# A change to a kernel

A Trainium2 kernel in Tile for eight cores. Each change is traced through the code before it is run; then its result is given, and at the end why.

## The inputs

From the reference program:

~~~python
D_MODEL = 1024
BATCH = 1
SEQ = 512
DEPTH = 1
HEAD_DIM = 64
SB_HEADS = 8
SW_HEADS = 8
SW_KV_HEADS = 2
SW_GROUP = SW_HEADS // SW_KV_HEADS
WINDOW = 128
BLOCK = 128
D_FF = 4 * D_MODEL
PLE_DIM = 256
N_BUCKETS = 32
MAX_DISTANCE = 128
EPS = 1e-6
SB_W = SB_HEADS * HEAD_DIM
SW_QW = SW_HEADS * HEAD_DIM
SW_KVW = SW_KV_HEADS * HEAD_DIM
IN_COLS = 3 * SB_W + SW_QW + 2 * SW_KVW + 2 * D_MODEL
kernel_name = "stick_breaking_swa_sink_hybrid_block"
_first_inputs = setup_float32
_narrow_inputs = setup_float32
_drawn_inputs = setup_float32
def setup_float32(seed: int = 0) -> dict:
    key = jax.random.key(0)
    ks = jax.random.split(key, 20)
    f32 = jnp.float32
    def nrm(k, shape, fan_in):
        return jax.random.normal(k, shape, f32) * (fan_in ** -0.5)
    return {
        "x": jax.random.normal(ks[0], (BATCH, SEQ, D_MODEL), f32),
        "p": jax.random.normal(ks[1], (DEPTH, BATCH, SEQ, PLE_DIM), f32),
        "w_in": nrm(ks[2], (DEPTH, D_MODEL, IN_COLS), D_MODEL),
        "w_up_a": nrm(ks[3], (DEPTH, SB_W, D_MODEL), SB_W),
        "w_up_b": nrm(ks[4], (DEPTH, SW_QW, D_MODEL), SW_QW),
        "w_o": nrm(ks[5], (DEPTH, D_MODEL, D_MODEL), D_MODEL),
        "w_ff1": nrm(ks[6], (DEPTH, D_MODEL, D_FF), D_MODEL),
        "w_ff2": nrm(ks[7], (DEPTH, D_FF, D_MODEL), D_FF),
        "w_pe": nrm(ks[8], (DEPTH, PLE_DIM, D_MODEL), PLE_DIM),
        "w_pg": nrm(ks[9], (DEPTH, D_MODEL, D_MODEL), D_MODEL),
        "g_mix": 1.0 + 0.01 * jax.random.normal(ks[10], (DEPTH, D_MODEL), f32),
        "g_mlp": 1.0 + 0.01 * jax.random.normal(ks[11], (DEPTH, D_MODEL), f32),
        "g_pe": 1.0 + 0.01 * jax.random.normal(ks[12], (DEPTH, D_MODEL), f32),
        "g_final": 1.0 + 0.01 * jax.random.normal(ks[13], (D_MODEL,), f32),
        "sinks": 0.5 * jax.random.normal(ks[14], (DEPTH, SW_HEADS), f32),
        "rel_bias": 0.5 * jax.random.normal(ks[15], (N_BUCKETS, SW_HEADS), f32),
    }
def setup_float32(seed=0):
    import zlib
    import numpy as np
    out = dict(_first_inputs(seed))
    spreads = {}
    factors = {}
    for name, (base, spread) in spreads.items():
        noise = np.random.default_rng([zlib.crc32(name.encode()), seed]).standard_normal(out[name].shape)
        drawn = base * np.exp(spread * noise) if base else spread * noise
        out[name] = __import__('jax').numpy.asarray(drawn.astype(out[name].dtype))
    for name, factor in factors.items():
        out[name] = (out[name] * factor).astype(out[name].dtype)
    return out
def setup_float32(seed=0):
    out = dict(_narrow_inputs(seed))
    wider = {'g_mix': 12.0, 'g_mlp': 7.61, 'g_pe': 12.0, 'g_final': 6.2, 'sinks': 12.0}
    for name, times in wider.items():
        mean = out[name].mean()
        out[name] = (mean + times * (out[name] - mean)).astype(out[name].dtype)
    return out
def setup_float32(seed=0):
    import zlib
    import numpy as np
    out = dict(_drawn_inputs(seed))
    spreads = {}
    factors = {'g_pe': 3.916}
    for name, (base, spread) in spreads.items():
        noise = np.random.default_rng([zlib.crc32(name.encode()), seed]).standard_normal(out[name].shape)
        drawn = base * np.exp(spread * noise) if base else spread * noise
        out[name] = __import__('jax').numpy.asarray(drawn.astype(out[name].dtype))
    for name, factor in factors.items():
        out[name] = (out[name] * factor).astype(out[name].dtype)
    return out
def setup_inputs():
    return {k: jnp.asarray(v).astype(jnp.bfloat16) for k, v in setup_float32(0).items()}
~~~

## The kernel

This version passes the check below. Lines that stand in the diff are not repeated here, as marked.

~~~python
import math
import numpy as np
import ml_dtypes
from concourse import mybir
import concourse.bass as bass
from concourse.replica_groups import get_cc_xor_peer_info
BF = mybir.dt.bfloat16
F32 = mybir.dt.float32
ACT = mybir.ActivationFunctionType
ALU = mybir.AluOpType
ALLC = ("core_a", "core_b", "hbm")
NEG = -1e30
EPS = 1e-6
def input_shard_spec():
    return {
        "p": (None, None, ALLC, None),
        "w_ff1": (None, None, ALLC),
        "w_ff2": (None, ALLC, None),
        "sinks": (None, ALLC),
        "rel_bias": (None, ALLC),
    }
def _bucket_table():
    d = np.arange(128)
    df = np.maximum(d, 1).astype(np.float32)
    large = 16 + (np.log(df / np.float32(16)) / np.float32(math.log(8.0)) * np.float32(16)).astype(np.int32)
# ... lines 26 to 54 stand in the diff
        tc.sbuf_pool(name="sb", bufs=1) as sb,
        tc.tile_pool(name="dr", bufs=1, space=bass.MemoryType.DRAM) as dr,
        tc.psum_pool(name="psA", bufs=8) as psp,
    ):
        def ps(shape, dt=F32, nm="ps"):
            return psp.tile(shape, dt, name=nm, tag="bank")
        g_send = sb.tile([128, 8, 2, 64], BF, name="g_send")
        g_recv = sb.tile([128, 8, 2, 64], BF, name="g_recv")
        o_send = sb.tile([128, 8, 64], BF, name="o_send")
        o_recv = sb.tile([128, 8, 64], BF, name="o_recv")
        NAG = 2
        h_send = [sb.tile([128, 4, 64], BF, name=f"h_send{j}") for j in range(NAG)]
        h_recv = [sb.tile([128, 8, 4, 64], BF, name=f"h_recv{j}") for j in range(NAG)]
        NRS = 4
# ... lines 69 to 107 stand in the diff
            nc.sync.dma_start(out=wqk[:, :, 192:256], in_=w_in[:, :, bass.ds(grp * 64 + 2048, 64)])
            nc.sync.dma_start(out=wv[:, :, 0:64], in_=w_in[:, :, bass.ds(pid * 64 + 1024, 64)])
            nc.sync.dma_start(out=wv[:, :, 64:128], in_=w_in[:, :, bass.ds(grp * 64 + 2176, 64)])
            nc.sync.dma_start(out=wg[:], in_=w_in[:, :, bass.ds(pid * 256 + 2304, 256)])
            xo = sb.tile([64, 1024], BF, name="xo")
            nc.sync.dma_start(out=xo[:], in_=x_in[bass.ds(pid * 64, 64), :])
            wab = sb.tile([128, 8, 1024], BF, name="wab")
            nc.sync.dma_start(out=wab[0:64], in_=ins["w_up_a"][0].rearrange("(h d) n -> d h n", d=64))
            nc.sync.dma_start(out=wab[64:128], in_=ins["w_up_b"][0].rearrange("(h d) n -> d h n", d=64))
# ... lines 117 to 135 stand in the diff
            nc.gpsimd.memset(hm[:], -0.5)
            onef = sb.tile([64, 128], F32, name="onef")
            nc.gpsimd.memset(onef[:], 1.0)
            def rsqrt_col(dst, ss, n, tagn):
# ... lines 140 to 188 stand in the diff
            base = gvd[:, 0:384]
            toe = bass.AP(tensor=base.tensor, offset=base.offset + 1, ap=[[1, 128], [1, 256]])
            nc.scalar.dma_start(out=bias[:], in_=toe)
            skp = ps([128, 1], nm="skp")
# ... lines 193 to 199 stand in the diff
                nc.tensor.matmul(zp[:], kT[0:64, s * 128:(s + 1) * 128], qT[0:64, s * 128:512], start=True, stop=False, skip_group_check=True)
                nc.tensor.matmul(zp[:, 0:128], ident, msk, start=False, stop=True, skip_group_check=True)
                z.append(zp)
            sc = [ps([128, 2, 256], nm=f"sc{j}") for j in range(2)]
# ... lines 204 to 219 stand in the diff
            nc.vector.reduce_max(mx[:, 0:1], sc[0][:, 0, 128:256], axis=mybir.AxisListType.X)
            nc.vector.reduce_max(mx[:, 1:2], sc[0][:, 1, :], axis=mybir.AxisListType.X)
# ... lines 222 to 245 stand in the diff
            pr = sb.tile([128, 4, 256], BF, name="pr")
            ptp = ps([128, 8, 128], BF, nm="ptp")
            for n in range(4):
                lo = 128 if n == 0 else 0
                nc.vector.tensor_scalar(pr[:, n, lo:256], e[:, n, lo:256], rd[:, n:n + 1], None, ALU.mult)
                for b in range(lo // 128, 2):
# ... lines 252 to 289 stand in the diff
            t1 = sb.tile([128, 512], BF, name="t1")
            t2 = sb.tile([128, 512], BF, name="t2")
            gf = g_recv[:].rearrange("p r m f -> p (r m f)")
            for hf in range(2):
                for m in range(hf * 4, hf * 4 + 4):
                    for h in range(8):
                        nc.tensor.matmul(ya[:, m * 64:(m + 1) * 64], wab[0:64, h, m * 128:(m + 1) * 128], o_recv[0:64, h, :], start=(h == 0), stop=(h == 7), skip_group_check=True)
                        nc.tensor.matmul(yb[:, m * 64:(m + 1) * 64], wab[64:128, h, m * 128:(m + 1) * 128], o_recv[64:128, h, :], start=(h == 0), stop=(h == 7), skip_group_check=True)
            for hf in range(2):
                c = slice(hf * 256, hf * 256 + 256)
                c2 = slice(512 + hf * 256, 512 + hf * 256 + 256)
                nc.vector.scalar_tensor_tensor(t1[:, c], gf[:, c], 1.0, ya[:, c], ALU.add, ALU.mult)
                nc.vector.scalar_tensor_tensor(t2[:, c], gf[:, c2], 1.0, yb[:, c], ALU.add, ALU.mult)
                nc.vector.tensor_tensor(mg[:, c], t1[:, c], t2[:, c], ALU.add)
            x1 = sb.tile([128, 8, 64], F32, name="x1")
            x1f = x1[:].rearrange("p a b -> p (a b)")
            for hf in range(2):
                xp = ps([128, 256], nm="xp")
                for m in range(4):
                    mm = hf * 4 + m
                    for k in range(8):
# ... lines 311 to 319 stand in the diff
            for k in range(8):
                nc.tensor.matmul(ssb[:], ones[:], sq1[:, k * 64:(k + 1) * 64], start=(k == 0), stop=(k == 7))
            rr = sb.tile([128, 64], F32, name="rr")
            nc.vector.tensor_scalar(rr[:], ssb[:], 1.0 / 1024, EPS, ALU.mult, ALU.add)
            nc.vector.reciprocal(rr[:], rr[:])
            hp = [ps([128, 512], nm=f"hp{m}") for m in range(4)]
            hid = [sb.tile([128, 512], BF, name=f"hid{m}") for m in range(4)]
            rl = [sb.tile([128, 512], BF, name=f"rl{m}") for m in range(4)]
            for k in range(4):
                for m in range(4):
                    nc.tensor.matmul(hp[m][:], wf1[:, k, m * 128:(m + 1) * 128], h_recv[0][:, :, k, :], start=(k == 0), stop=False, skip_group_check=True)
            for m in range(4):
                for k in range(4, 8):
                    nc.tensor.matmul(hp[m][:], wf1[:, k, m * 128:(m + 1) * 128], h_recv[1][:, :, k - 4, :], start=False, stop=(k == 7), skip_group_check=True)
                nc.scalar.activation(rl[m][:], hp[m][:], ACT.Relu)
                nc.vector.tensor_tensor(hid[m][:], rl[m][:], rl[m][:], ALU.mult)
            for j in range(NRS):
                for mm in range(2):
                    md = j * 2 + mm
                    fp = ps([128, 512], nm="fp")
                    for k in range(4):
                        nc.tensor.matmul(fp[:], wf2[:, k, md * 128:(md + 1) * 128], hid[k][:], start=(k == 0), stop=(k == 3))
                    src = fp[:].rearrange("p (a b) -> p a b", b=64)
                    if mm == 0:
                        nc.vector.tensor_copy(r_send[j][:, :, mm, :], src)
                    else:
# ... lines 346 to 351 stand in the diff
            sq2 = sb.tile([128, 8, 64], BF, name="sq2")
            tmp = sb.tile([128, 8, 64], F32, name="tmp")
            for j in range(NRS):
                xr = ps([128, 2, 64], nm="xr")
                for r in range(8):
                    nc.tensor.matmul(xr[:], ident, r_recv[j][:, r], start=(r == 0), stop=(r == 7))
# ... lines 358 to 376 stand in the diff
            lgs = sb.tile([128, 8, 64], F32, name="lgs")
            th = sb.tile([128, 8, 64], F32, name="th")
            for hf in range(2):
                lg = ps([128, 4, 64], nm="lg")
                for m in range(4):
# ... lines 382 to 393 stand in the diff
                nc.tensor.matmul(ss3[:], sq3[:, k, :], ones[:, 0:1], start=(k == 0), stop=(k == 7))
            r4 = sb.tile([64, 1], F32, name="r4")
            rsqrt_col(r4[:], ss3[:], 64, "d")
            yn = ps([64, 8, 128], BF, nm="yn")
            for k in range(8):
                nc.tensor.transpose(yn[:, k, :], yb16[:, k, :], ident)
# ... lines 400 to 414 stand in the diff
~~~

## The check

Each version is built for the chip and then run in the instruction-level simulator with its race detector on. The run must end, and the outputs must be finite and agree with the reference within bounds. A version can fail by a data race, a semaphore race, a deadlock, NaN or inf, wrong values, a read of memory that it has not written, or a refusal by the build. The simulator fills memory that was never written with NaN and refuses most reads of bytes that still belong to an earlier tile. Tile gives a tile its slot at its first write; tiles of one tag take their slots in the order in which the code first writes them, while other ready work may be reordered; a deadlock over slots is found when the kernel is built.

## Change 1, to the kernel above

~~~diff
--- before.py
+++ after.py
@@ -26,29 +26,27 @@
     large = np.minimum(large, 31)
     return np.where(d < 16, d, large)
 def _consts():
-    c = np.zeros((128, 640), np.float32)
+    c = np.zeros((128, 1024), np.float32)
     i = np.arange(128)
     c[:, 0:128] = np.eye(128)
     c[:, 128:256] = np.eye(128)[::-1]
     c[:, 256:384] = -(i[:, None] >= i[None, :]).astype(np.float32)
     c[:, 384:512] = -1.0
     c[:, 512:640] = np.where(i[:, None] < i[None, :], 0.0, NEG)
-    oh = np.zeros((32, 384), np.float32)
-    mk = np.full((1, 384), NEG, np.float32)
+    oh = c[0:32, 640:1024]
+    mk = c[32:33, 640:1024]
+    mk[:] = NEG
     b = _bucket_table()
     for u in range(129, 257):
         oh[b[256 - u], u] = 1.0
         mk[0, u] = 0.0
-    return c, oh, mk
+    return c
 def kernel(tc, ins, outs):
     nc = tc.nc
     G = [list(range(8))]
-    cst, oh, mk = _consts()
+    cst = _consts()
     bf16 = ml_dtypes.bfloat16
     cst_d = nc.inline_tensor(cst.astype(bf16))
-    oh_d = nc.inline_tensor(oh.astype(bf16))
-    mk_d = nc.inline_tensor(mk.astype(np.float32))
-    id_d = nc.inline_tensor(np.eye(64, dtype=np.float32))
     x_in = ins["x"][0]
     w_in = ins["w_in"][0].rearrange("(k p) n -> p k n", p=128)
     with (
@@ -69,39 +67,45 @@
         r_send = [sb.tile([128, 8, 2, 64], BF, name=f"r_send{j}") for j in range(NRS)]
         r_recv = [sb.tile([128, 8, 2, 64], BF, name=f"r_recv{j}") for j in range(NRS)]
         f_send = sb.tile([64, 1024], BF, name="f_send")
-        f_recv = sb.tile([64, 8, 1024], BF, name="f_recv")
+        f_recv = sb.tile([128, 4, 1024], BF, name="f_recv")
         shared = [g_recv, o_recv, *h_recv, *r_recv, f_recv]
         with tc.collective(replica_groups=G, shared_outs=[t[:] for t in shared], sems=9) as cc:
             sem_g, sem_o, sem_h0, sem_h1, sr0, sr1, sr2, sr3, sem_f = cc.sems
             sem_h = [sem_h0, sem_h1]
             sem_r = [sr0, sr1, sr2, sr3]
+            junk = sb.tile([128, 512], BF, name="junk")
+            nc.vector.memset(junk[:], 0.0)
+            dmy = sb.tile([128, 1], F32, name="dmy")
+            nc.vector.memset(dmy[:], 0.0)
+            nc.scalar.activation(dmy[:], dmy[:], ACT.Exp)
+            wp = ps([128, 512], nm="wp")
+            for j in range(9):
+                nc.tensor.matmul(wp[:], junk[:, 0:128], junk[:], start=True, stop=True)
             xt = [sb.tile([128, 1024], BF, name=f"x{t}") for t in range(4)]
-            grow = sb.tile([1, 1024], BF, name="grow")
-            nc.scalar.dma_start(out=grow[:], in_=ins["g_mix"][:])
-            for t in range(4):
-                nc.sync.dma_start(out=xt[t][:], in_=x_in[t * 128:(t + 1) * 128, :])
-            cb = sb.tile([128, 640], BF, name="cb")
-            nc.scalar.dma_start(out=cb[:], in_=cst_d[:])
+            cb = sb.tile([128, 1024], BF, name="cb")
             ident, jrev, tri, negs, msk = (cb[:, j * 128:(j + 1) * 128] for j in range(5))
-            ohb = sb.tile([32, 384], BF, name="ohb")
-            nc.scalar.dma_start(out=ohb[:], in_=oh_d[:])
-            mkb = sb.tile([1, 384], F32, name="mkb")
-            nc.scalar.dma_start(out=mkb[:], in_=mk_d[:])
+            ohb = cb[0:32, 640:1024]
+            mkb = cb[32:33, 640:1024]
+            g32 = sb.tile([32, 128], BF, name="g32")
             rbc = sb.tile([32, 1], BF, name="rbc")
+            snk1 = sb.tile([1, 1], BF, name="snk1")
+            nc.sync.dma_start(out=xt[0][:], in_=x_in[0:128, :])
+            nc.scalar.dma_start(out=cb[:, 0:128], in_=cst_d[:, 0:128])
+            nc.sync.dma_start(out=xt[1][:], in_=x_in[128:256, :])
+            nc.scalar.dma_start(out=g32[0:8], in_=ins["g_mix"][0].rearrange("(k p) -> k p", p=128))
+            nc.sync.dma_start(out=xt[2][:], in_=x_in[256:384, :])
+            nc.scalar.dma_start(out=g32[8:16], in_=ins["g_mlp"][0].rearrange("(k p) -> k p", p=128))
+            nc.sync.dma_start(out=xt[3][:], in_=x_in[384:512, :])
+            nc.scalar.dma_start(out=g32[16:24], in_=ins["g_pe"][0].rearrange("(k p) -> k p", p=128))
+            nc.scalar.dma_start(out=g32[24:32], in_=ins["g_final"][:].rearrange("(k p) -> k p", p=128))
             nc.scalar.dma_start(out=rbc[:], in_=ins["rel_bias"][:])
-            snk1 = sb.tile([1, 1], BF, name="snk1")
             nc.scalar.dma_start(out=snk1[:], in_=ins["sinks"][:])
-            id64 = sb.tile([64, 64], F32, name="id64")
-            nc.scalar.dma_start(out=id64[:], in_=id_d[:])
-            gv = sb.tile([128, 3, 8], BF, name="gv")
-            for j, nm in enumerate(("g_mlp", "g_pe")):
-                nc.scalar.dma_start(out=gv[:, j, :], in_=ins[nm][:].rearrange("o (k p) -> p (o k)", p=128))
-            nc.scalar.dma_start(out=gv[:, 2, :], in_=ins["g_final"][:].rearrange("(k p) -> p k", p=128))
             pid = nc.sync.partition_id()
             grp = pid // 4
             wqk = sb.tile([128, 8, 256], BF, name="wqk")
             wv = sb.tile([128, 8, 128], BF, name="wv")
             wg = sb.tile([128, 8, 256], BF, name="wg")
+            nc.sync.dma_start(out=cb[:, 128:1024], in_=cst_d[:, 128:1024])
             nc.sync.dma_start(out=wqk[:, :, 0:64], in_=w_in[:, :, bass.ds(pid * 64, 64)])
             nc.sync.dma_start(out=wqk[:, :, 64:128], in_=w_in[:, :, bass.ds(pid * 64 + 1536, 64)])
             nc.sync.dma_start(out=wqk[:, :, 128:192], in_=w_in[:, :, bass.ds(pid * 64 + 512, 64)])
@@ -117,19 +121,6 @@
             wo = sb.tile([128, 8, 1024], BF, name="wo")
             wo_d = ins["w_o"][0].rearrange("(k p) n -> p k n", p=128)
             nc.sync.dma_start(out=wo[:, 0:4], in_=wo_d[:, 0:4])
-            nc.sync.dma_start(out=wo[:, 4:8], in_=wo_d[:, 4:8])
-            wf1 = sb.tile([128, 8, 512], BF, name="wf1")
-            nc.sync.dma_start(out=wf1[:], in_=ins["w_ff1"][0].rearrange("(k p) n -> p k n", p=128))
-            wf2 = sb.tile([128, 4, 1024], BF, name="wf2")
-            nc.sync.dma_start(out=wf2[:], in_=ins["w_ff2"][0].rearrange("(k p) n -> p k n", p=128))
-            pt = sb.tile([64, 256], BF, name="pt")
-            nc.sync.dma_start(out=pt[:], in_=ins["p"][0, 0])
-            wpe = sb.tile([128, 2, 1024], BF, name="wpe")
-            nc.sync.dma_start(out=wpe[:], in_=ins["w_pe"][0].rearrange("(k p) n -> p k n", p=128))
-            wpg = sb.tile([128, 8, 1024], BF, name="wpg")
-            wpg_d = ins["w_pg"][0].rearrange("(k p) n -> p k n", p=128)
-            nc.sync.dma_start(out=wpg[:, 0:4], in_=wpg_d[:, 0:4])
-            nc.sync.dma_start(out=wpg[:, 4:8], in_=wpg_d[:, 4:8])
             ones = sb.tile([128, 128], BF, name="ones")
             nc.gpsimd.memset(ones[:], 1.0)
             hm = sb.tile([128, 1], F32, name="hm")
@@ -140,49 +131,31 @@
                 mean = sb.tile([n, 1], F32, name="mean" + tagn)
                 nc.vector.tensor_scalar(mean[:], ss, 1.0 / 1024, EPS, ALU.mult, ALU.add)
                 nc.gpsimd.tensor_tensor(dst, mean[:], hm[0:n], ALU.pow)
-            gb = sb.tile([128, 1024], BF, name="gb")
-            for j in range(2):
-                gp = ps([128, 512], nm="gp")
-                nc.tensor.matmul(gp[:], ones[0:1, :], grow[:, j * 512:(j + 1) * 512], start=True, stop=True)
-                nc.scalar.copy(gb[:, j * 512:(j + 1) * 512], gp[:])
+            gvp0 = ps([128, 32], BF, nm="gvp0")
+            nc.tensor.transpose(gvp0[:], g32[:], ident[0:32, 0:32])
+            gv4 = sb.tile([128, 32], BF, name="gv4")
+            nc.vector.tensor_copy(gv4[:], gvp0[:])
+            gv = gv4[:].rearrange("p (j k) -> p j k", k=8)
             hT = sb.tile([128, 8, 512], BF, name="hT")
             ss0 = sb.tile([128, 4], F32, name="ss0")
             r0 = sb.tile([128, 4], F32, name="r0")
+            sq0 = sb.tile([128, 1024], BF, name="sq0")
             for t in range(4):
-                hn = sb.tile([128, 1024], BF, name=f"hn{t}")
-                if t % 2 == 0:
-                    nc.scalar.activation(hn[:], xt[t][:], ACT.Square, accum_out=ss0[:, t:t + 1])
-                else:
-                    nc.vector.scalar_tensor_tensor(hn[:], xt[t][:], 1.0, xt[t][:], ALU.mult, ALU.mult, accum_out=ss0[:, t:t + 1])
+                nc.scalar.activation(sq0[:], xt[t][:], ACT.Square, accum_out=ss0[:, t:t + 1])
                 rsqrt_col(r0[:, t:t + 1], ss0[:, t:t + 1], 128, f"a{t}")
-                nc.vector.scalar_tensor_tensor(hn[:], xt[t][:], r0[:, t:t + 1], gb[:], ALU.mult, ALU.mult)
-                tp = ps([128, 8, 128], BF, nm="tp")
-                for k in range(8):
-                    nc.tensor.transpose(tp[:, k, :], hn[:, k * 128:(k + 1) * 128], ident)
-                if t % 2 == 0:
-                    nc.scalar.copy(hT[:, :, t * 128:(t + 1) * 128], tp[:])
-                else:
-                    nc.vector.tensor_copy(hT[:, :, t * 128:(t + 1) * 128], tp[:])
-            qT = sb.tile([128, 512], BF, name="qT")
-            kT = sb.tile([128, 512], BF, name="kT")
-            qp = ps([128, 512], nm="qp")
-            kp = ps([128, 512], nm="kp")
-            for k in range(8):
-                nc.tensor.matmul(qp[:], wqk[:, k, 0:128], hT[:, k, :], start=(k == 0), stop=(k == 7))
-            nc.scalar.mul(qT[:], qp[:], 0.125)
-            for k in range(8):
-                nc.tensor.matmul(kp[:], wqk[:, k, 128:256], hT[:, k, :], start=(k == 0), stop=(k == 7))
-            nc.vector.tensor_copy(kT[:], kp[:])
-            vt = sb.tile([128, 4, 128], BF, name="vt")
-            vp = ps([128, 4, 128], nm="vp")
-            for t in range(4):
-                for k in range(8):
-                    nc.tensor.matmul(vp[:, t, :], hT[:, k, t * 128:(t + 1) * 128], wv[:, k, :], start=(k == 0), stop=(k == 7), skip_group_check=True)
-            nc.vector.tensor_copy(vt[:], vp[:])
+                dr0 = sb.tile([128, 128], BF, name=f"dr0{t}")
+                nc.vector.tensor_scalar(dr0[:], ident, r0[:, t:t + 1], None, ALU.mult)
+                for hf in range(2):
+                    tp = ps([128, 4, 128], nm="tp")
+                    for k in range(4):
+                        kk = hf * 4 + k
+                        nc.tensor.matmul(tp[:, k, :], xt[t][:, kk * 128:(kk + 1) * 128], dr0[:], start=True, stop=True, skip_group_check=True)
+                    nc.vector.tensor_tensor(hT[:, hf * 4:hf * 4 + 4, t * 128:(t + 1) * 128], tp[:], gv[:, 0, hf * 4:hf * 4 + 4].unsqueeze(2).to_broadcast([128, 4, 128]), ALU.mult)
             gvp = ps([1, 384], nm="gvp")
-            nc.tensor.matmul(gvp[:], rbc[:], ohb[:], start=True, stop=True)
+            nc.tensor.matmul(gvp[:], rbc[:], ohb, start=True, stop=False, skip_group_check=True)
+            nc.tensor.matmul(gvp[:], ones[32:33, 0:1], mkb, start=False, stop=True, skip_group_check=True)
             gvs = sb.tile([1, 384], BF, name="gvs")
-            nc.vector.tensor_tensor(gvs[:], gvp[:], mkb[:], ALU.add)
+            nc.vector.tensor_copy(gvs[:], gvp[:])
             gvd = dr.tile([1, 512], BF, name="gvd")
             nc.scalar.dma_start(out=gvd[:, 0:384], in_=gvs[:])
             bias = sb.tile([128, 256], BF, name="bias")
@@ -193,7 +166,18 @@
             nc.tensor.matmul(skp[:], ones[0:1, :], snk1[:], start=True, stop=True)
             snk = sb.tile([128, 1], F32, name="snk")
             nc.vector.tensor_copy(snk[:], skp[:])
+            qT = sb.tile([128, 512], BF, name="qT")
+            kT = sb.tile([128, 512], BF, name="kT")
+            qp = ps([128, 512], nm="qp")
+            kp = ps([128, 512], nm="kp")
+            for k in range(8):
+                nc.tensor.matmul(qp[:], wqk[:, k, 0:128], hT[:, k, :], start=(k == 0), stop=(k == 7))
+            nc.scalar.mul(qT[:], qp[:], 0.125)
+            for k in range(8):
+                nc.tensor.matmul(kp[:], wqk[:, k, 128:256], hT[:, k, :], start=(k == 0), stop=(k == 7))
+            nc.vector.tensor_copy(kT[:], kp[:])
             z = []
+            spt = []
             for s in range(4):
                 n = 512 - 128 * s
                 zp = ps([128, n], nm=f"z{s}")
@@ -204,16 +188,11 @@
             for n in range(4):
                 dst = sc[n // 2]
                 j = n % 2
-                if n == 0:
-                    nc.tensor.matmul(dst[:, 0, 128:256], qT[64:128, 0:128], kT[64:128, 0:128], start=True, stop=False, skip_group_check=True)
-                    nc.tensor.matmul(dst[:, 0, 128:256], jrev, bias[:, 128:256], start=False, stop=True, skip_group_check=True)
-                else:
-                    nc.tensor.matmul(dst[:, j, :], qT[64:128, n * 128:(n + 1) * 128], kT[64:128, (n - 1) * 128:(n + 1) * 128], start=True, stop=False, skip_group_check=True)
-                    nc.tensor.matmul(dst[:, j, :], jrev, bias[:], start=False, stop=True, skip_group_check=True)
-            spt = []
+                lo = 128 if n == 0 else 0
+                nc.tensor.matmul(dst[:, j, lo:256], qT[64:128, n * 128:(n + 1) * 128], kT[64:128, (n - 1) * 128 + lo:(n + 1) * 128], start=True, stop=False, skip_group_check=True)
+                nc.tensor.matmul(dst[:, j, lo:256], jrev, bias[:, lo:256], start=False, stop=True, skip_group_check=True)
             for s in range(4):
-                n = 512 - 128 * s
-                sp_ = sb.tile([128, n], BF, name=f"sp{s}")
+                sp_ = sb.tile([128, 512 - 128 * s], BF, name=f"sp{s}")
                 nc.scalar.activation(sp_[:], z[s][:], ACT.Softplus)
                 spt.append(sp_)
             mx = sb.tile([128, 4], F32, name="mx")
@@ -222,24 +201,33 @@
             nc.vector.reduce_max(mx[:, 2:4], sc[1][:], axis=mybir.AxisListType.X)
             nm = sb.tile([128, 4], F32, name="nm")
             nc.vector.tensor_scalar(nm[:], mx[:], snk[:, 0:1], -1.0, ALU.max, ALU.mult)
+            vt = sb.tile([128, 4, 128], BF, name="vt")
+            vp = ps([128, 4, 128], nm="vp")
+            for t in range(4):
+                for k in range(8):
+                    nc.tensor.matmul(vp[:, t, :], hT[:, k, t * 128:(t + 1) * 128], wv[:, k, :], start=(k == 0), stop=(k == 7), skip_group_check=True)
+            nc.vector.tensor_copy(vt[:], vp[:])
             for s in range(4):
                 for jb in range(s, 4):
                     nc.tensor.matmul(z[s][:, (jb - s) * 128:], tri if jb == s else negs, spt[jb][:], start=False, stop=True, skip_group_check=True)
+            gts = []
+            for m in range(2):
+                gp2 = ps([128, 512], nm="gp2")
+                for k in range(8):
+                    nc.tensor.matmul(gp2[:], wg[:, k, m * 128:(m + 1) * 128], hT[:, k, :], start=(k == 0), stop=(k == 7))
+                gts.append(gp2)
+            e = sb.tile([128, 4, 256], BF, name="e")
+            den = sb.tile([128, 4], F32, name="den")
+            es = sb.tile([128, 4], F32, name="es")
+            for n in range(4):
+                lo = 128 if n == 0 else 0
+                nc.scalar.activation(e[:, n, lo:256], sc[n // 2][:, n % 2, lo:256], ACT.Exp, bias=nm[:, n:n + 1], accum_out=den[:, n:n + 1])
+            nc.scalar.activation(es[:], nm[:], ACT.Exp, bias=snk[:, 0:1])
             at = []
             for s in range(4):
                 a_ = sb.tile([128, 512 - 128 * s], BF, name=f"at{s}")
                 nc.scalar.activation(a_[:], z[s][:], ACT.Exp)
                 at.append(a_)
-            oa = ps([128, 512], nm="oa")
-            for s in range(4):
-                nc.tensor.matmul(oa[0:64, s * 128:], vt[:, s, 0:64], at[s][:], start=(s == 0), stop=(s == 3), skip_group_check=True)
-            e = sb.tile([128, 4, 256], BF, name="e")
-            den = sb.tile([128, 4], F32, name="den")
-            es = sb.tile([128, 4], F32, name="es")
-            nc.scalar.activation(es[:], nm[:], ACT.Exp, bias=snk[:, 0:1])
-            for n in range(4):
-                lo = 128 if n == 0 else 0
-                nc.scalar.activation(e[:, n, lo:256], sc[n // 2][:, n % 2, lo:256], ACT.Exp, bias=nm[:, n:n + 1], accum_out=den[:, n:n + 1])
             nc.vector.tensor_tensor(den[:], den[:], es[:], ALU.add)
             rd = sb.tile([128, 4], F32, name="rd")
             nc.vector.reciprocal(rd[:], den[:])
@@ -252,38 +240,33 @@
                     nc.tensor.transpose(ptp[:, 2 * n + b, :], pr[:, n, b * 128:(b + 1) * 128], ident)
             prT = sb.tile([128, 8, 128], BF, name="prT")
             nc.vector.tensor_copy(prT[:, 1:8], ptp[:, 1:8])
+            oa = ps([128, 512], nm="oa")
+            for s in range(4):
+                nc.tensor.matmul(oa[0:64, s * 128:], vt[:, s, 0:64], at[s][:], start=(s == 0), stop=(s == 3), skip_group_check=True)
             ob = ps([128, 512], nm="ob")
             for n in range(4):
                 if n > 0:
                     nc.tensor.matmul(ob[64:128, n * 128:(n + 1) * 128], vt[:, n - 1, 64:128], prT[:, 2 * n, :], start=True, stop=False, skip_group_check=True)
                 nc.tensor.matmul(ob[64:128, n * 128:(n + 1) * 128], vt[:, n, 64:128], prT[:, 2 * n + 1, :], start=(n == 0), stop=True, skip_group_check=True)
-            nc.vector.tensor_copy(o_send[0:64].rearrange("p a b -> p (a b)"), oa[0:64, :])
-            nc.scalar.copy(o_send[64:128].rearrange("p a b -> p (a b)"), ob[64:128, :])
+            nc.scalar.copy(o_send[0:64].rearrange("p a b -> p (a b)"), oa[0:64, :])
+            nc.vector.tensor_copy(o_send[64:128].rearrange("p a b -> p (a b)"), ob[64:128, :])
             for m in range(2):
-                gp2 = ps([128, 512], nm="gp2")
-                for k in range(8):
-                    nc.tensor.matmul(gp2[:], wg[:, k, m * 128:(m + 1) * 128], hT[:, k, :], start=(k == 0), stop=(k == 7))
-                nc.scalar.activation(g_send[:, :, m, :], gp2[:].rearrange("p (a b) -> p a b", b=64), ACT.Tanh, scale=0.5)
+                nc.scalar.activation(g_send[:, :, m, :], gts[m][:].rearrange("p (a b) -> p a b", b=64), ACT.Tanh, scale=0.5)
             inc = cc.remote_dma_broadcast_einops(g_recv[:], g_send[:], remote_sem=sem_g, rearrange="R p S m f -> S p R m f")
             cc.wait_inc(sem_g, inc, acquire=[g_recv[:]])
             inc = cc.remote_dma_broadcast_einops(o_recv[:], o_send[:], remote_sem=sem_o, rearrange="R p S f -> S p R f")
+            o_trig = cc.last_trigger
             cc.wait_inc(sem_o, inc, acquire=[o_recv[:]])
+            def after(dma, trig):
+                tc.add_manual_dep(dma.ins, trig.ins.name, mybir.DependencyInfo(mybir.DependencyClass.Sync, mybir.DependencyReason.DATA), reason="after the exchange")
+            after(nc.sync.dma_start(out=wo[:, 4:8], in_=wo_d[:, 4:8]), o_trig)
+            wf1 = sb.tile([128, 8, 512], BF, name="wf1")
+            nc.sync.dma_start(out=wf1[:], in_=ins["w_ff1"][0].rearrange("(k p) n -> p k n", p=128))
             xop = ps([128, 8, 64], BF, nm="xop")
             for k in range(8):
                 nc.tensor.transpose(xop[:, k, :], xo[:, k * 128:(k + 1) * 128], ident[0:64, 0:64])
             xoT = sb.tile([128, 512], BF, name="xoT")
             nc.vector.tensor_copy(xoT[:], xop[:].rearrange("p a b -> p (a b)"))
-            ptp2 = ps([128, 2, 64], BF, nm="ptp2")
-            for k in range(2):
-                nc.tensor.transpose(ptp2[:, k, :], pt[:, k * 128:(k + 1) * 128], ident[0:64, 0:64])
-            pT = sb.tile([128, 2, 64], BF, name="pT")
-            nc.vector.tensor_copy(pT[:], ptp2[:])
-            pep = ps([128, 512], nm="pep")
-            for m in range(8):
-                for k in range(2):
-                    nc.tensor.matmul(pep[:, m * 64:(m + 1) * 64], wpe[:, k, m * 128:(m + 1) * 128], pT[:, k, :], start=(k == 0), stop=(k == 1), skip_group_check=True)
-            peh = sb.tile([128, 512], F32, name="peh")
-            nc.scalar.mul(peh[:], pep[:], 0.5)
             ya = ps([128, 512], nm="ya")
             yb = ps([128, 512], nm="yb")
             mg = sb.tile([128, 512], BF, name="mg")
@@ -311,9 +294,19 @@
                         nc.tensor.matmul(xp[:, m * 64:(m + 1) * 64], wo[:, k, mm * 128:(mm + 1) * 128], mg[:, k * 64:(k + 1) * 64], start=(k == 0), stop=(k == 7), skip_group_check=True)
                 c = slice(hf * 256, hf * 256 + 256)
                 nc.vector.scalar_tensor_tensor(x1f[:, c], xp[:], 0.5, xoT[:, c], ALU.mult, ALU.add)
-                nc.vector.tensor_tensor(h_send[hf][:], x1[:, hf * 4:hf * 4 + 4, :], gv[:, 0, hf * 4:hf * 4 + 4].unsqueeze(2).to_broadcast([128, 4, 64]), ALU.mult)
+                nc.vector.tensor_tensor(h_send[hf][:], x1[:, hf * 4:hf * 4 + 4, :], gv[:, 1, hf * 4:hf * 4 + 4].unsqueeze(2).to_broadcast([128, 4, 64]), ALU.mult)
                 inc = cc.remote_dma_broadcast_einops(h_recv[hf][:], h_send[hf][:], remote_sem=sem_h[hf], repeat="R p m f -> S p R m f")
                 cc.wait_inc(sem_h[hf], inc, acquire=[h_recv[hf][:]])
+            wf2 = sb.tile([128, 4, 1024], BF, name="wf2")
+            after(nc.sync.dma_start(out=wf2[:], in_=ins["w_ff2"][0].rearrange("(k p) n -> p k n", p=128)), cc.last_trigger)
+            pt = sb.tile([64, 256], BF, name="pt")
+            nc.sync.dma_start(out=pt[:], in_=ins["p"][0, 0])
+            wpe = sb.tile([128, 2, 1024], BF, name="wpe")
+            nc.sync.dma_start(out=wpe[:], in_=ins["w_pe"][0].rearrange("(k p) n -> p k n", p=128))
+            wpg = sb.tile([128, 8, 1024], BF, name="wpg")
+            wpg_d = ins["w_pg"][0].rearrange("(k p) n -> p k n", p=128)
+            nc.sync.dma_start(out=wpg[:, 0:4], in_=wpg_d[:, 0:4])
+            nc.sync.dma_start(out=wpg[:, 4:8], in_=wpg_d[:, 4:8])
             sq1 = sb.tile([128, 512], BF, name="sq1")
             nc.scalar.activation(sq1[:], x1f, ACT.Square)
             ssb = ps([128, 64], nm="ssb")
@@ -346,6 +339,17 @@
                         nc.scalar.copy(r_send[j][:, :, mm, :], src)
                 inc = cc.remote_dma_broadcast_einops(r_recv[j][:], r_send[j][:], remote_sem=sem_r[j], rearrange="R p S m f -> S p R m f")
                 cc.wait_inc(sem_r[j], inc, acquire=[r_recv[j][:]])
+            ptp2 = ps([128, 2, 64], BF, nm="ptp2")
+            for k in range(2):
+                nc.tensor.transpose(ptp2[:, k, :], pt[:, k * 128:(k + 1) * 128], ident[0:64, 0:64])
+            pT = sb.tile([128, 2, 64], BF, name="pT")
+            nc.vector.tensor_copy(pT[:], ptp2[:])
+            pep = ps([128, 512], nm="pep")
+            for m in range(8):
+                for k in range(2):
+                    nc.tensor.matmul(pep[:, m * 64:(m + 1) * 64], wpe[:, k, m * 128:(m + 1) * 128], pT[:, k, :], start=(k == 0), stop=(k == 1), skip_group_check=True)
+            peh = sb.tile([128, 512], F32, name="peh")
+            nc.scalar.mul(peh[:], pep[:], 0.5)
             x2 = sb.tile([128, 8, 64], F32, name="x2")
             x2f = x2[:].rearrange("p a b -> p (a b)")
             x2g = sb.tile([128, 8, 64], BF, name="x2g")
@@ -358,19 +362,13 @@
                 m = slice(2 * j, 2 * j + 2)
                 nc.vector.tensor_tensor(tmp[:, m], xr[:], rr[:].unsqueeze(1).to_broadcast([128, 2, 64]), ALU.mult)
                 nc.vector.tensor_tensor(x2[:, m], tmp[:, m], x1[:, m], ALU.add)
-                nc.vector.tensor_tensor(x2g[:, m], x2[:, m], gv[:, 1, m].unsqueeze(2).to_broadcast([128, 2, 64]), ALU.mult)
+                nc.vector.tensor_tensor(x2g[:, m], x2[:, m], gv[:, 2, m].unsqueeze(2).to_broadcast([128, 2, 64]), ALU.mult)
                 nc.scalar.activation(sq2[:, m], x2[:, m], ACT.Square)
             ss2 = ps([64, 1], nm="ss2")
             for k in range(8):
                 nc.tensor.matmul(ss2[:], sq2[:, k, :], ones[:, 0:1], start=(k == 0), stop=(k == 7))
             r3 = sb.tile([64, 1], F32, name="r3")
             rsqrt_col(r3[:], ss2[:], 64, "c")
-            dg = sb.tile([64, 64], F32, name="dg")
-            nc.vector.tensor_scalar(dg[:], id64[:], r3[:, 0:1], None, ALU.mult)
-            r3p = ps([128, 64], nm="r3p")
-            nc.tensor.matmul(r3p[:], onef[:], dg[:], start=True, stop=True)
-            r3b = sb.tile([128, 64], F32, name="r3b")
-            nc.vector.tensor_copy(r3b[:], r3p[:])
             x3 = sb.tile([128, 8, 64], F32, name="x3")
             yb16 = sb.tile([128, 8, 64], BF, name="yb16")
             sq3 = sb.tile([128, 8, 64], BF, name="sq3")
@@ -382,12 +380,19 @@
                     mm = hf * 4 + m
                     for k in range(8):
                         nc.tensor.matmul(lg[:, m, :], wpg[:, k, mm * 128:(mm + 1) * 128], x2g[:, k, :], start=(k == 0), stop=(k == 7), skip_group_check=True)
+                if hf == 0:
+                    dg = sb.tile([64, 64], F32, name="dg")
+                    nc.vector.tensor_scalar(dg[:], ident[0:64, 0:64], r3[:, 0:1], None, ALU.mult)
+                    r3p = ps([128, 64], nm="r3p")
+                    nc.tensor.matmul(r3p[:], onef[:], dg[:], start=True, stop=True)
+                    r3b = sb.tile([128, 64], F32, name="r3b")
+                    nc.vector.tensor_copy(r3b[:], r3p[:])
                 m = slice(hf * 4, hf * 4 + 4)
                 nc.vector.tensor_tensor(lgs[:, m], lg[:], r3b[:].unsqueeze(1).to_broadcast([128, 4, 64]), ALU.mult)
                 nc.scalar.activation(th[:, m], lgs[:, m], ACT.Tanh, scale=0.5)
                 nc.vector.scalar_tensor_tensor(th[:, m], th[:, m], 1.0, peh[:].rearrange("p (a b) -> p a b", b=64)[:, m], ALU.add, ALU.mult)
                 nc.vector.tensor_tensor(x3[:, m], th[:, m], x2[:, m], ALU.add)
-                nc.vector.tensor_tensor(yb16[:, m], x3[:, m], gv[:, 2, m].unsqueeze(2).to_broadcast([128, 4, 64]), ALU.mult)
+                nc.vector.tensor_tensor(yb16[:, m], x3[:, m], gv[:, 3, m].unsqueeze(2).to_broadcast([128, 4, 64]), ALU.mult)
                 nc.scalar.activation(sq3[:, m], x3[:, m], ACT.Square)
             ss3 = ps([64, 1], nm="ss3")
             for k in range(8):
@@ -400,15 +405,18 @@
             ynf = yn[:].rearrange("p a b -> p (a b)")
             nc.vector.tensor_scalar(f_send[:, 0:512], ynf[:, 0:512], r4[:, 0:1], None, ALU.mult)
             nc.scalar.mul(f_send[:, 512:1024], ynf[:, 512:1024], r4[:, 0:1])
+            nc.sync.dma_start(out=outs[0][0, 0:64, :], in_=f_send[:], cond=(pid == 0))
             for arm in tc.SwitchCoreId([mybir.EngineType.Pool], n=128):
                 r = arm.logical % 8
                 if r != 0:
                     info = get_cc_xor_peer_info(arm.logical, r)
-                    cc.remote_dma(f_recv[:, r, :], f_send[:], remote_sem=sem_f, pid=info.peer_pid, routing_id=info.peer_routing_id, dma_engine_mask=info.peer_dma_mask)
+                    cc.remote_dma(f_recv[(r % 2) * 64:(r % 2) * 64 + 64, r // 2, :], f_send[:], remote_sem=sem_f, pid=info.peer_pid, routing_id=info.peer_routing_id, dma_engine_mask=info.peer_dma_mask)
                 else:
                     tot = 0
                     for q in range(1, 8):
                         tot += bin(get_cc_xor_peer_info(arm.logical + q, q).peer_dma_mask).count("1")
                     cc.wait_inc(sem_f, tot, acquire=[f_recv[:]])
-        nc.vector.tensor_copy(f_recv[:, 0, :], f_send[:])
-        nc.sync.dma_start(out=outs[0][0].rearrange("(r p) n -> p r n", p=64), in_=f_recv[:], cond=(pid == 0))
+            od = outs[0][0].rearrange("(t p) n -> p t n", p=128)
+            for t in range(4):
+                lo = 64 if t == 0 else 0
+                nc.sync.dma_start(out=od[lo:128, t], in_=f_recv[lo:128, t, :], cond=(pid == 0))
~~~

### Trace

1. Hunks in order.
- Constants: `c` becomes [128, 1024]; `oh` and `mk` are views of it.
- Load block: `f_recv` becomes [128, 4, 1024]; adds `junk`, `dmy`, bank tile `wp`, `cb` in two DMAs, `g32`, reordered loads.
- `wo[:, 4:8]`, `wf1`, `wf2`, `pt`, `wpe`, `wpg` loads move later.
- Norm: `gvp0` transpose, `gv4`, `dr0{t}`, `tp` by matmul; `gvp` gets a second matmul.
- `qp`/`kp` move below `skp`; `sc` loop merged; `vp`, `gts`, `e`, `oa` reordered.
- `o_send` copies swap engines; `after(...)` dependencies added.
- `ptp2`/`pep` move after the `r` exchanges; `gv` indices shift by one; `dg`/`r3p` move into the `hf` loop.
- The final gather writes `f_recv` by halves; output goes in five DMAs.

2. Do the constants keep their values? `oh = c[0:32, 640:1024]` and `mk = c[32:33, 640:1024]` are basic slices, so `mk[:] = NEG` and the loop write into `c`. The rows are disjoint. Columns 0:640 are unchanged. `cb[:, 0:128]` and `cb[:, 128:1024]` together cover all 1024 columns, so `ohb` and `mkb` have writers before `gvp`. Closed.

3. Are the gains in place? `g32` rows 0:8, 8:16, 16:24 and 24:32 receive g_mix, g_mlp, g_pe, g_final, each viewed as [8, 128]. The transpose of [32, 128] gives [128, 32] BF in a BF PSUM tile, with a 32x32 identity. Row j*8+k becomes `gv[:, j, k]`. Readers now use 0 (hT), 1 (h_send), 2 (x2g), 3 (yb16). Every shift agrees with its name.

4. Is the new `hT` right? For t=0, hf=0, k=0 the product is `xt[0][:, 0:128].T @ dr0`, which is x transposed with column scale r0; kk runs 0..3, then 4..7. `tp` is F32 [128, 4, 128], 2 KiB, one bank. The DVE multiply has one PSUM input and a broadcast SBUF input. For t=3, hf=1 it writes `hT[:, 4:8, 384:512]`. `sq0` is rewritten by the same engine each trip and only its accumulator is read. One extra bf16 rounding of r0 is of the input's own precision. Values hold.

5. The `gvp` pair. First: `matmul(gvp[:], rbc[:], ohb, start=True, stop=False, ...)`, with `rbc` [32, 1] and `ohb` on partitions 0:32: K=32, M=1, N=384. Second: `matmul(gvp[:], ones[32:33, 0:1], mkb, start=False, stop=True, ...)`, both operands on partition 32: K=1, M=1, N=384. Operand partitions match and `ones` is filled by the memset. Arithmetically bias plus mask accumulates in one bank: the first sets the bits of columns 0:384, the second adds.
Are the two writes ordered in the array? By the Trainium skill's TensorE page the row tile follows from the operands' start partition, so the first sits in row group 0 and the second in row group 1. These row groups are disjoint, so the two can run concurrently, starting nanoseconds apart. Both write partition 0 of the same bank over the same 384 columns.

6. Does anything separate them? Both are TensorE instructions, adjacent in the code, with no engine between. Under Tile two TensorE instructions get queue order only, with no wait, and that suffices except across row tiles. The Trainium skill's PSUM page says different row tiles cannot access one bank at the same time, that software must order them, and that the collision is raised at 4 or more fp32 columns. Here there are 384.
Compare neighbours: `zp` pairs K=64 at 0:64 with K=128 `ident`, whose rows overlap; `sc` pairs 64:128 with K=128 `jrev`; `ya` and `yb` use rows 0:64 and 64:128 but separate tiles. Only `gvp` has disjoint row groups in one bank. The old DVE add of `mkb`, with its wait on the matmul, is gone. This stays open as a bank conflict.

7. Bank slots. `z0`-`z3`, `sc0`, `sc1` take six, `vp` seven, the first `gp2` eight. The second `gp2` needs a release: `vp` frees after the `vt` copy, which depends on nothing later. `ptp` needs `pr`, hence the `e` activations, which free `sc`; `oa` and `ob` find slots of `sc` or `z` after the Exps. `gts` frees at the Tanh. `lg`, `r3p`, second `lg` have few live neighbours. `wp` has no reader and frees after nine matmuls. No cycle.

8. Can `after` make a cycle? `wo[:, 4:8]` waits for the `o` trigger, which needs `o_send`. `xp` needs `wo`, and the `h` triggers need `xp`. `wf2` waits for the last `h` trigger, and its readers are the `fp` matmuls, later. SP order agrees with this. Closed.

9. The output. r=1 lands on partitions 64:128, t=0, giving rows 64:128; r=2 on 0:64, t=1, rows 128:192; r=7 on 64:128, t=3, rows 448:512. `f_recv[0:64, 0]` is unwritten, and `lo = 64` skips it; rows 0:64 come from `f_send`. `wait_inc(..., acquire=[f_recv[:]])` precedes the reads. `f_recv` drops from 16 to 8 KiB per partition, so space shrinks there.

10. `dg` reads bf16 `ident[0:64, 0:64]` with F32 `r3` and writes F32, and `onef` is F32. `r3b` is written at hf=0 before its first read. Fine.

11. Everything but the `gvp` pair closes. That pair is two row tiles accumulating into one bank with queue order alone. The forecast is a PSUM bank conflict reported as a race; the remaining doubt is whether the second, tiny matmul is treated as overlapping in time with the first.

Verdict before the run: it fails with a data race (chance of passing: 36 in 100).

### Result

The version failed with a data race.

~~~text
concourse.bass_interp.WorkerRaceCondition: Worker process crashed during simulation: 1 (exit code 1), 2 (exit code 1), 3 (exit code 1), 4 (exit code 1), 5 (exit code 1), 6 (exit code 1), 7 (exit code 1), 8 (exit code 1)
Worker 1 raised bass_rust.PsumBankConflict: PSUM bank conflict (core 0): PE WRITE(gvp_264) and the earlier PE WRITE(gvp_264) both use PSUM bank 1, partitions 0-31, and nothing orders them: the earlier instruction is PE instruction #86 and engine PE is only synchronized with PE instructions through #52. PSUM collision: two Tensor Engine matmuls from different row tiles (stationary operands at SBUF partitions 0 and 32, tiling mode 32x32) write the same PSUM bank quadrant (partitions 0-0 and 0-0) without ordering. The PE array runs different row tiles of one tiling mode concurrently; on trn2 this [cut]
Prior Instruction I-265 :  PE Matmult wait:S[DMAHW1_88]>=32 out=[dt.float32@gvp_264_set:[[384, 1], [1, 384]]] in=[dt.bfloat16@cb_143_set+640:[[1024, 32], [1, 384]], dt.bfloat16@rbc_145_set:[[1, 32], [1, 1]]] start_tensor_calc=True stop_tensor_calc=False tile_size=(32, 32) tile_position=(0, 0) ldweights=False  layer=timed_kernel
Current Instruction I-266 :  PE Matmult out=[dt.float32@gvp_264_set:[[384, 1], [1, 384]]] in=[dt.bfloat16@cb_143_set+33408:[[1024, 1], [1, 384]], dt.bfloat16@ones_178_set+4096:[[128, 1], [1, 1]]] start_tensor_calc=False stop_tensor_calc=True tile_size=(32, 32) tile_position=(32, 0) ldweights=False  update:S[PE_88]+=2 layer=timed_kernel
Prior Instruction Traceback:
File "kernel.py", line 155, in kernel
nc.tensor.matmul(gvp[:], rbc[:], ohb, start=True, stop=False, skip_group_check=True)
~~~

## Trying a fix

Steps 5 and 6 found it: I-265 (`rbc`/`ohb`, position (0, 0)) and I-266 (`ones[32:33]`/`mkb`, position (32, 0)) write `gvp` in bank 1, unordered. Moving the mask row to partition 0 puts both in one row tile; queue order suffices there, and the mask stays folded.

~~~diff
--- before.py
+++ after.py
@@ -27,5 +27,5 @@
     return np.where(d < 16, d, large)
 def _consts():
-    c = np.zeros((128, 1024), np.float32)
+    c = np.zeros((128, 1408), np.float32)
     i = np.arange(128)
     c[:, 0:128] = np.eye(128)
@@ -35,5 +35,5 @@
     c[:, 512:640] = np.where(i[:, None] < i[None, :], 0.0, NEG)
     oh = c[0:32, 640:1024]
-    mk = c[32:33, 640:1024]
+    mk = c[0:1, 1024:1408]
     mk[:] = NEG
     b = _bucket_table()
@@ -83,8 +83,8 @@
                 nc.tensor.matmul(wp[:], junk[:, 0:128], junk[:], start=True, stop=True)
             xt = [sb.tile([128, 1024], BF, name=f"x{t}") for t in range(4)]
-            cb = sb.tile([128, 1024], BF, name="cb")
+            cb = sb.tile([128, 1408], BF, name="cb")
             ident, jrev, tri, negs, msk = (cb[:, j * 128:(j + 1) * 128] for j in range(5))
             ohb = cb[0:32, 640:1024]
-            mkb = cb[32:33, 640:1024]
+            mkb = cb[0:1, 1024:1408]
             g32 = sb.tile([32, 128], BF, name="g32")
             rbc = sb.tile([32, 1], BF, name="rbc")
@@ -106,5 +106,5 @@
             wv = sb.tile([128, 8, 128], BF, name="wv")
             wg = sb.tile([128, 8, 256], BF, name="wg")
-            nc.sync.dma_start(out=cb[:, 128:1024], in_=cst_d[:, 128:1024])
+            nc.sync.dma_start(out=cb[:, 128:1408], in_=cst_d[:, 128:1408])
             nc.sync.dma_start(out=wqk[:, :, 0:64], in_=w_in[:, :, bass.ds(pid * 64, 64)])
             nc.sync.dma_start(out=wqk[:, :, 64:128], in_=w_in[:, :, bass.ds(pid * 64 + 1536, 64)])
@@ -154,5 +154,5 @@
             gvp = ps([1, 384], nm="gvp")
             nc.tensor.matmul(gvp[:], rbc[:], ohb, start=True, stop=False, skip_group_check=True)
-            nc.tensor.matmul(gvp[:], ones[32:33, 0:1], mkb, start=False, stop=True, skip_group_check=True)
+            nc.tensor.matmul(gvp[:], ones[0:1, 0:1], mkb, start=False, stop=True, skip_group_check=True)
             gvs = sb.tile([1, 384], BF, name="gvs")
             nc.vector.tensor_copy(gvs[:], gvp[:])
~~~

Both `gvp` matmuls now start at partition 0 with 32x32 tiles, so they share tile position (0, 0) and land in issue order. The one-hot rows keep columns 640:1024 and the mask takes 1024:1408, both loaded before use. `cb` grows by 768 bytes per partition against 8 KiB given back by `f_recv`. The remaining doubt is a later fault that the early stop hid, in the moved loads or the final gather. Chance of passing: 87 in 100.

The patched version passed the check.

The run confirms that the two writes into `gvp` need no further order once both operand pairs start at partition 0, and that the loads, exchanges and gather, run only together, hide no second fault in the simulator; the patched version was not run on a chip. The patch cures the fault: the mask stays folded into PSUM. It costs 768 more bytes per partition in `cb`, which the second constant DMA also has to move.

## Why change 1 failed

The PSUM page gives the deciding rule: different row tiles may not access one PSUM bank at the same time, and software must order them. Queue order under Tile does not cover that case. Before the change `gvp` had a single TensorE writer, and the mask was added on the Vector engine. A chip would be harmed: the page measured this pairing on trn2 as error 1004 at 4 or more fp32 columns per matmul.

The trace in hindsight. Steps 5 and 6 decided it, by the true cause, and both hold. Step 6's claim that "Only `gvp` has disjoint row groups in one bank" holds in the printed lines: the `z` and `sc` groups follow a 64-row matmul with a full 128-row one, and `ya` and `yb` are separate tiles.

Step 11's doubt is settled: the checker asks for an order between row tiles, not proof of overlap. The second matmul is tiny only in its one row; it streams 384 columns like the first. The patched version keeps the parts that steps 7 to 10 examined, and it passed with all of them together in the simulator.

To carry over. When an elementwise add is folded into a PSUM accumulation group by a second matmul, compare the operands' start partitions and row counts of both: disjoint row tiles of one tiling mode writing one bank × quadrant need an order that Tile's queue order does not give.
